# A change to a kernel

A Trainium2 kernel in Tile for eight cores. Each change is traced through the code before it is run; then its result is given, and at the end why.

## The inputs

From the reference program:

~~~python
D_MODEL = 2048
BATCH = 1
SEQ = 256
DEPTH = 1
CHUNK = 64
PLE_DIM = 256
D_FF = 5632
DN_HEADS = 16
DN_HEAD_DIM = 128
DN_WIDTH = DN_HEADS * DN_HEAD_DIM
DN_CONV = 4
SB_HEADS = 16
SB_HEAD_DIM = 128
SB_WIDTH = SB_HEADS * SB_HEAD_DIM
SB_BLOCK = 128
IN_WIDTH = 4 * DN_WIDTH + 2 * DN_HEADS + 3 * SB_WIDTH + 2 * D_MODEL
NORM_EPS = 1e-6
L2_EPS = 1e-6
kernel_name = "hybrid_deltanet_stickbreaking_macaron_block"
_drawn_inputs = setup_float32
def setup_float32(seed: int = 0) -> dict:
    key = jax.random.key(0)
    ks = jax.random.split(key, 32)
    L, D = DEPTH, D_MODEL
    def w(k, shape, fan_in):
        return jax.random.normal(k, shape, jnp.float32) * (fan_in ** -0.5)
    def gain(k, n):
        return 1.0 + 0.02 * jax.random.normal(k, (L, n), jnp.float32)
    dt = jnp.exp(jax.random.uniform(ks[20], (L, DN_HEADS), jnp.float32,
                                    minval=math.log(1e-3), maxval=math.log(1e-1)))
    return {
        "x": jax.random.normal(ks[0], (BATCH, SEQ, D), jnp.float32),
        "p": jax.random.normal(ks[1], (L, BATCH, SEQ, PLE_DIM), jnp.float32),
        "ffn1_norm_pre": gain(ks[2], D),
        "ffn1_w_gate": w(ks[3], (L, D, D_FF), D),
        "ffn1_w_up": w(ks[4], (L, D, D_FF), D),
        "ffn1_w_down": w(ks[5], (L, D_FF, D), D_FF),
        "ffn1_norm_post": gain(ks[6], D),
        "mix_norm_pre": gain(ks[7], D),
        "w_in": w(ks[8], (L, D, IN_WIDTH), D),
        "dn_conv_w": w(ks[9], (L, DN_CONV, 3 * DN_WIDTH), DN_CONV),
        "dn_A_log": jnp.log(jax.random.uniform(ks[10], (L, DN_HEADS), jnp.float32, minval=1.0, maxval=16.0)),
        "dn_dt_bias": dt + jnp.log(-jnp.expm1(-dt)),
        "dn_out_norm": gain(ks[11], DN_HEAD_DIM),
        "w_branch_dn": w(ks[12], (L, DN_WIDTH, D), DN_WIDTH),
        "w_branch_sb": w(ks[13], (L, SB_WIDTH, D), SB_WIDTH),
        "w_out": w(ks[14], (L, D, D), D),
        "mix_norm_post": gain(ks[15], D),
        "ffn2_norm_pre": gain(ks[16], D),
        "ffn2_w_gate": w(ks[17], (L, D, D_FF), D),
        "ffn2_w_up": w(ks[18], (L, D, D_FF), D),
        "ffn2_w_down": w(ks[19], (L, D_FF, D), D_FF),
        "ffn2_norm_post": gain(ks[21], D),
        "ple_norm_pre": gain(ks[22], D),
        "ple_w_gate": w(ks[23], (L, D, D), D),
        "ple_w_proj": w(ks[24], (L, PLE_DIM, D), PLE_DIM),
        "ple_norm_post": gain(ks[25], D),
    }
def setup_float32(seed=0):
    import zlib
    import numpy as np
    out = dict(_drawn_inputs(seed))
    spreads = {}
    factors = {'ffn1_norm_pre': 3.777,
     'ffn1_norm_post': 5.432,
     'mix_norm_pre': 3.091,
     'dn_out_norm': 17.883,
     'mix_norm_post': 12.123,
     'ffn2_norm_pre': 24.178,
     'ffn2_norm_post': 35.697,
     'ple_norm_pre': 34.348,
     'ple_norm_post': 23.066}
    for name, (base, spread) in spreads.items():
        noise = np.random.default_rng([zlib.crc32(name.encode()), seed]).standard_normal(out[name].shape)
        drawn = base * np.exp(spread * noise) if base else spread * noise
        out[name] = __import__('jax').numpy.asarray(drawn.astype(out[name].dtype))
    for name, factor in factors.items():
        out[name] = (out[name] * factor).astype(out[name].dtype)
    return out
def setup_inputs():
    return {k: jnp.asarray(v).astype(jnp.bfloat16) for k, v in setup_float32(0).items()}
~~~

## The kernel

This version passes the check below. Parts that the changes do not touch are left out, as marked.

~~~python
import contextlib
import math
import ml_dtypes
import numpy as np
from concourse import bass, mybir
BF = mybir.dt.bfloat16
F32 = mybir.dt.float32
F16 = mybir.dt.float16
AF = mybir.ActivationFunctionType
ALU = mybir.AluOpType
AX = mybir.AxisListType
RG = [list(range(8))]
# ... lines 13 to 18 left out
NSLOT = 11
# ... lines 20 to 35 left out
def _constants():
# ... lines 37 to 47 left out
    for lv in range(7):
        s = 1 << lv
        mats.append((r // (2 * s) == c // (2 * s)) & ((r // s) % 2 == 1) & ((c // s) % 2 == 0))
    return np.concatenate([np.asarray(m, np.float32) for m in mats], axis=1).astype(ml_dtypes.bfloat16)
class Flow:
    def __init__(self, **free):
        self.t, self.lt, self.ev, self.gens, self.n = 0.0, 0.0, {}, [], 0
        self.clock = {}
        self.free = {k: [0.0] * v for k, v in free.items()}
    def spawn(self, prio, gen):
        self.gens.append([prio, self.n, gen, max(self.t, self.lt), None])
        self.n += 1
    def fire(self, name, dt=0.0):
        self.ev[name] = max(self.t, self.lt) + dt
    def rel(self, pool, n=1):
        self.free[pool] += [max(self.t, self.lt)] * n
    def op(self, eng, dur):
        end = max(self.clock.get(eng, 0.0), self.lt + 0.15) + dur
        self.clock[eng] = self.lt = end
# ... lines 67 to 79 left out
    def run(self):
        while self.gens:
# ... lines 82 to 91 left out
            if best[4] is not None and best[4][0] == "acq":
# ... lines 93 to 104 left out
            elif y[0] == "prio":
# ... lines 106 to 129 left out
def sy():
    yield ("sy",)
def z(dt):
    yield ("z", dt)
def ev(name):
    yield ("ev", name)
def acq(pool, n=1):
    yield ("acq", pool, n)
def pe(us):
    yield ("pe", us)
def prio(p):
    yield ("prio", p)
def _select():
    m = np.zeros((8, 32, 4), np.float32)
    for c in range(8):
        for k in range(2):
            m[c, 2 * c + k, k] = -1.0
            m[c, 16 + 2 * c + k, 2 + k] = 1.0
    return m.reshape(256, 4)
def kernel(tc, ins, outs):
# ... lines 150 to 156 stand in the diff
        cst = ent(tc.sbuf_pool(name="cst", bufs=1))
# ... lines 158 to 174 stand in the diff
        gnames = ["ffn1_norm_pre", "ffn1_norm_post", "mix_norm_pre", "mix_norm_post", "ffn2_norm_pre", "ffn2_norm_post", "ple_norm_pre"]
        gr = cst.tile([128, 128], BF, name="gr")
        warm = cst.tile([128, 128], BF, name="warm")
        V.memset(warm[:], 0.0)
        V.memset(gr[:], 0.0)
        cdram = nc.inline_tensor(_constants(), name="kconst")
# ... lines 181 to 187 left out
        xn = [wtile([128, D]) for _ in range(2)]
# ... lines 189 to 194 left out
        dtz = cst.tile([128, 4], BF, name="dtz")
        alog = cst.tile([128, 2], BF, name="alog")
        sel = cst.tile([32, 4], F32, name="sel")
# ... lines 198 to 201 left out
        V.memset(dtz[:], 0.0)
# ... lines 203 to 206 left out
        def wdma(out, in_, mb):
# ... lines 208 to 210 left out
            chain.append(d)
            Loader.td = max(Loader.td, fl.t) + mb * 3.2
        def colblock(name, src, cn, wait=True):
            yield from acq("w")
# ... lines 215 to 221 left out
        def halfblock(name, w, n):
            yield from acq("w")
# ... lines 224 to 230 left out
        def rowblock(name, w, r0, nr):
            yield from acq("w")
# ... lines 233 to 241 left out
        def done(name):
            W[name][1] -= 1
            if W[name][1] == 0:
                fl.rel("w")
# ... lines 246 to 251 left out
        def downblock(i, n):
            yield from acq("w")
# ... lines 254 to 266 left out
        def small_loads():
# ... lines 268 to 277 left out
            G.dma_start(out=dtz[:, 2:4], in_=ins["dn_dt_bias"][0, bass.ds(gp * 2, 2)].partition_broadcast(128))
            G.dma_start(out=sel[:], in_=sdram[bass.ds(gp * 32, 32), :])
# ... lines 280 to 310 left out
        identh = cst.tile([128, 128], F16, name="identh")
        g0 = cst.tile([128, 16], F32, name="g0")
        onesf = cst.tile([128, 128], F32, name="onesf")
        trif = cst.tile([128, 128], F32, name="trif")
# ... lines 315 to 320 left out
        eA = cst.tile([128, 2], F32, name="eA")
        V.memset(onesf[:], 1.0)
        for xp in xpad:
            V.memset(xp[:, :, 0:3], 0.0)
        hid = []
        for b in range(2):
# ... lines 327 to 359 stand in the diff
            yield from ev("consts")
            V.tensor_copy(trif[:], tri_le)
            A.activation(eA[:], alog[:], AF.Exp)
            fl.fire("dg")
# ... lines 364 to 371 stand in the diff
            pT = act.tile([128, 2, 256], BF, name="pT")
            V.tensor_copy(pT[:].rearrange("p k t -> p (k t)"), pps[:, 0:512])
            yield from pe(4 * MM)
            yield from sy()
            for b in range(2):
# ... lines 377 to 383 stand in the diff
            return gT[:, k * 16:(k + 1) * 16].unsqueeze(2).to_broadcast([128, 16, 16])
        def first_norm(b):
            xh, xh2 = wtile([128, 1024], F16), wtile([128, 1024], F16)
            ss = tmp.tile([128, 2], F32, name="ss", tag="ss")
            with fl.off():
                A.activation(xh[:, 0:1024], xn[b][:, 0:1024], AF.Square, accum_out=ss[:, 0:1])
            V.tensor_tensor_reduce(xh2[:], xn[b][:, 1024:2048], xn[b][:, 1024:2048], 1.0, 0.0, ALU.mult, ALU.add, accum_out=ss[:, 1:2])
# ... lines 391 to 393 left out
            V.tensor_reduce(r[:], ss[:], axis=AX.X, op=ALU.add)
            A.activation(r[:], r[:], AF.Ln, bias=EPS, scale=1.0 / D)
            A.activation(r[:], r[:], AF.Exp, scale=-0.5)
            yield from sy()
            uT = act.tile([128, 16, 128], F16, name="uT", tag=f"uT{b}")
            with fl.off():
                A.activation(xh2[:], xn[b][:, 1024:2048], AF.Copy, scale=r[:])
# ... lines 401 to 408 stand in the diff
                if q == 0:
                    V.tensor_tensor(uT[:, 0:8], tp[:].rearrange("p (j t) -> p j t", j=8), g0[:, 0:8].unsqueeze(2).to_broadcast([128, 8, 128]), op=ALU.mult)
# ... lines 411 to 417 stand in the diff
        def ag(dst, src, b, pat="R p f -> S p R f"):
            with tc.collective(replica_groups=RG, shared_outs=[dst], sems=1, stream=b) as cc:
                (s,) = cc.sems
                inc = cc.remote_dma_broadcast_einops(dst, src, remote_sem=s, repeat=pat)
                cc.wait_inc(s, inc, acquire=[dst])
        def a2a(dst, src, b):
# ... lines 424 to 436 left out
        def swiglu(b, name, out_ap, g_ps, u_ps, shape, pool="acc"):
            yield from acq("sg")
            e = tmp.tile(shape, F32, name="sg", tag="sg")
            yield from sigmoid(e[:], g_ps)
            V.tensor_tensor(e[:], e[:], g_ps, op=ALU.mult)
            yield from sy()
            V.tensor_tensor(out_ap, e[:], u_ps, op=ALU.mult)
            fl.rel("sg")
            fl.rel(pool)
            fl.fire(name)
        def swiglu_tail(b, name, hd, ps, pool):
            yield from acq("sg")
            u = tmp.tile([64, 128], F32, name="ut", tag="ut", bufs=1)
            e = tmp.tile([64, 128], F32, name="sg", tag="sg")
            with fl.off():
                A.copy(u[:], ps[64:128, 0:128])
            yield from sigmoid(e[:], ps[0:64, 0:128])
            V.tensor_tensor(e[:], e[:], ps[0:64, 0:128], op=ALU.mult)
            yield from sy()
            V.tensor_tensor(hd[0:64, 5, :], e[:], u[:], op=ALU.mult)
            fl.rel("sg")
            fl.rel(pool)
            fl.fire(name)
# ... lines 460 to 463 left out
        def ffn_gu(i, b, rhs):
            hd = hid[b]
            yield from ev(f"gate{i}0")
            yield from acq("acc")
            ps = accb()
            for m in range(2):
                yield from gu_mm(ps[:, m * 128:(m + 1) * 128], W[f"gate{i}0"][0], m, rhs)
            yield from ev(f"up{i}0")
            for m in range(2):
                yield from gu_mm(ps[:, 256 + m * 128:256 + (m + 1) * 128], W[f"up{i}0"][0], m, rhs)
            fl.spawn(-6 + b, swiglu(b, f"hid{i}{b}0", hd[:, 0:2, :], ps[:, 0:256].rearrange("p (m t) -> p m t", m=2), ps[:, 256:512].rearrange("p (m t) -> p m t", m=2), [128, 2, 128]))
            done(f"gate{i}0")
# ... lines 476 to 482 stand in the diff
                    w[n] = W[f"{k}{i}{n + 1}"][0]
            def half_mm(ps_ap, w, c0, js, first, last):
                for j in js:
                    T.matmul(ps_ap, w[j // 8][:, j % 8, c0:c0 + 128], rhs(j), start=j == 0 and (first or not early), stop=j == 15 and (last or not early))
                    yield ("pe", MM)
# ... lines 488 to 492 left out
            def pair(ps, js):
                for m in range(2):
                    yield from half_mm(ps[:, m * 128:(m + 1) * 128], wg, m * 128, js, m == 0, False)
                    yield from half_mm(ps[:, 256 + m * 128:256 + (m + 1) * 128], wu, m * 128, js, False, m == 1)
            def single(ps, js):
# ... lines 498 to 513 stand in the diff
                for (mm, end), ps in zip(parts, banks):
                    yield from mm(ps, range(8, 16))
# ... lines 516 to 524 stand in the diff
                for k in ("gate", "up"):
                    done(f"{k}{i}{n + 1}")
        def row_out(nk, lhsT, rhs, ready=None, after=None):
            dp = act.tile([128, 8, 256], BF, name="dp", tag="dpart", bufs=2)
            dv = dp[:].rearrange("p s (j t) -> p j s t", j=16)
            for q in range(4):
                if ready:
                    yield from ready(q)
                yield from acq("acc")
                ps = accb()
# ... lines 535 to 541 left out
                fl.rel("acc")
# ... lines 543 to 545 left out
        def down(i, b):
            dp = act.tile([128, 8, 256], BF, name="dp", tag="dpart", bufs=2)
            dv = dp[:].rearrange("p s (j t) -> p j s t", j=16)
            def mm(ps, q, ks):
                w = W[f"down{i}{q}"][0]
                for k in ks:
                    for jj in range(4):
                        T.matmul(ps[:, jj * 128:(jj + 1) * 128], w[:, k, jj * 128:(jj + 1) * 128], hid[b][:, k, :], start=k == 0 and jj == 0, stop=k == 4 and jj == 3)
                        yield ("pe", MM)
            def end(ps, q):
                A.copy(dv[:, 4 * q:4 * q + 4], ps[:].rearrange("p (j s t) -> p j s t", j=4, s=8))
                fl.rel("acc")
                done(f"down{i}{q}")
            for k in (0, 1, 3):
                yield from ev(f"hid{i}{b}{k}")
            ks = (0, 1, 2, 3, 5, 4)
            early = []
            for q in range(2):
                yield from ev(f"down{i}{q}")
                yield from acq("acc")
                early.append(accb())
                yield from mm(early[q], q, ks[:5])
            yield from ev(f"hid{i}{b}2")
            for q in range(4):
                if q < 2:
                    yield from mm(early[q], q, ks[5:])
                    end(early[q], q)
                else:
                    yield from ev(f"down{i}{q}")
                    yield from acq("acc")
                    ps = accb()
                    yield from mm(ps, q, ks)
                    end(ps, q)
            return dp
        hh_sum = [None] * 2
        def h_square(b):
            yield from ev("h")
            sq = tmp.tile([128, 16, 16], F32, name="sq", tag=f"nfg{b}", bufs=1)
            A.activation(sq[:], h[:, b], AF.Square)
# ... lines 585 to 597 stand in the diff
            yield from prio(-3)
            a2a(rv[:], dp[:], b)
# ... lines 600 to 607 stand in the diff
            yield from sy()
            f = fp[:, 0:256].rearrange("p (j t) -> p j t", j=16)
            t3 = tmp.tile([128, 3, 16, 16], BF, name="t3", tag=f"nt3{b}", bufs=1)
            hn = tmp.tile([128, 16, 16], F32, name="hn", tag=f"nhn{b}", bufs=1)
            fn = tmp.tile([128, 16, 16], F32, name="fn", tag=f"nfn{b}", bufs=1)
            fg = tmp.tile([128, 16, 16], F32, name="fg", tag=f"nfg{b}", bufs=1)
            V.tensor_tensor(fg[:], f, gain(kpost), op=ALU.mult)
            with fl.off():
                A.activation(t3[:, 0], f, AF.Square)
            yield from sy()
            with fl.off():
# ... lines 619 to 630 stand in the diff
            yield from sy()
            r = tmp.tile([128, 16], F32, name="r", tag=f"nr{b}", bufs=1)
            A.activation(r[:], ps[:, 0:16], AF.Ln, bias=EPS, scale=1.0 / D)
            yield from sy()
            A.activation(r[:], r[:], AF.Exp, bias=lnscale, scale=-0.5)
# ... lines 636 to 639 left out
            V.tensor_tensor(q[:], q[:], ps[:, 16:32], op=ALU.add)
# ... lines 641 to 643 left out
            V.tensor_tensor(q[:], q[:], hh_sum[b][:], op=ALU.add)
# ... lines 645 to 653 left out
            V.tensor_tensor(hn[:], hn[:], fn[:], op=ALU.add)
            yield from sy()
            us = tmp.tile([128, 256], F16, name="us", tag=f"nus{b}", bufs=1)
# ... lines 657 to 659 left out
            uT = act.tile([128, 8, 256], F16, name="uT", tag=f"uT{b}")
            ag(uT[:], us[:], b)
            if tj and b == 1:
                fl.fire("last")
                for _ in range(36):
                    T.matmul(ps[:, 0:128], ident, ident, start=True, stop=True)
# ... lines 666 to 672 stand in the diff
            yield from prio(b)
            return uT
        LNH = math.log(0.5)
        LNQ = -0.5 * math.log(128.0)
        skT = act.tile([128, 2, 2, 128], BF, name="skT")
        svt = act.tile([128, 2, 2, 128], BF, name="svt")
        state = act.tile([128, 2, 128], BF, name="state")
        zg, sg, o_src = [None] * 2, [None] * 2, [None] * 2
# ... lines 681 to 689 left out
        def dn_proj(b, rhs):
            def part(nme, i0):
                yield from acq("acc")
                p = accb()
                yield from w_tiles(p, [nme], rhs)
                A.copy(xpad[i0 // 2][:, :, 3 + b * 128:131 + b * 128], p[:, 0:256].rearrange("p (i t) -> p i t", i=2))
                fl.rel("acc")
                fl.fire(f"xpad{i0}{b}")
            yield from part("in1", 2)
            yield from ev("consts")
            yield from acq("acc")
            p3 = accb()
            for j in range(16):
                T.matmul(p3[0:32, 0:128], wba[:, j, :], rhs(j), start=j == 0, stop=j == 15)
                yield ("pe", MM)
# ... lines 705 to 723 stand in the diff
                    T.matmul(dst, dg[:, (i // 2) * 8 + tap * 2 + i % 2, :], xpad[i // 2][:, i % 2, b * 128 + tap:b * 128 + tap + 128], start=tap == 0, stop=tap == 3)
                    yield ("pe", MM)
            def silu(out_ap, ps_ap, e):
                yield from sigmoid(e, ps_ap)
                V.tensor_tensor(out_ap, e, ps_ap, op=ALU.mult)
# ... lines 729 to 735 stand in the diff
                yield from sy()
                A.activation(ya[:], ya[:], AF.Exp, scale=-1.0)
                yield from sy()
                A.activation(ya[:], ya[:], AF.Ln, bias=1.0)
                yield from sy()
                V.scalar_tensor_tensor(y[:], y[:], 0.0, ya[:], op0=ALU.max, op1=ALU.add)
# ... lines 742 to 744 left out
                yield from sy()
                gB = dn.tile([128, 2, 128], F32, name="gB", bufs=1)
                V.tensor_copy(gB[:], g[:].unsqueeze(2).to_broadcast([128, 2, 128]))
                yield from sy()
                beta = st["beta"] = dn.tile([128, 2], F32, name="beta")
# ... lines 750 to 763 stand in the diff
                yield from sy()
                st["dec"] = dec
                fl.fire(key("dec"))
                yield from sy()
                for hh in range(2):
                    V.scalar_tensor_tensor(dec[:, 0, hh, :], gps[:, hh * 128:(hh + 1) * 128], gc[:, hh:hh + 1], mneg, op0=ALU.subtract, op1=ALU.min)
                yield from sy()
                A.activation(dec[:, 0], dec[:, 0], AF.Exp)
                yield from sy()
                ecol = st["ecol"] = dn.tile([128, 2], F32, name="ecol")
                if b == 0:
                    gl = gps.rearrange("p (h t) -> p h t", h=2)[:, :, 127:128]
                    V.tensor_tensor(ecol[:], gl.rearrange("p h o -> p (h o)"), gc[:], op=ALU.subtract)
# ... lines 777 to 779 left out
                else:
                    egB = st["egB"] = dn.tile([128, 2, 128], F32, name="egB", bufs=1)
                    A.activation(egB[:].rearrange("p h t -> p (h t)"), gps, AF.Exp)
                    yield from sy()
                    A.activation(ecol[:], gc[:], AF.Exp)
                    yield from sy()
                    V.tensor_tensor(ecol[:], ecol[:], beta[:], op=ALU.mult)
                    yield from sy()
# ... lines 788 to 798 stand in the diff
                tpk = gps[:, 128:256].bitcast(F16)
                for hh in range(2):
# ... lines 801 to 808 stand in the diff
                    yield from sy()
                fl.fire(key("kcvb"))
            def l2n(a, bias):
                ps = wps if a else qps
                e = dn.tile([128, 256], F32, name=f"sqk{a}", bufs=1)
                rr = dn.tile([128, 256], F32, name=f"rr{a}", bufs=1)
                yield from silu(e[:], ps, e[:])
# ... lines 816 to 824 left out
                V.tensor_tensor(qk[:, a].rearrange("p h t -> p (h t)"), e[:], rr[:], op=ALU.mult)
                yield from sy()
            def q_path():
                yield from ev(f"xpad0{b}")
                for i in (0, 1):
                    yield from conv(i, qps[:, i * 128:(i + 1) * 128])
                yield from l2n(0, LNQ)
                yield from ev(key("k"))
                for hh in range(2):
# ... lines 834 to 847 stand in the diff
            fl.spawn(-5, v_path())
            fl.spawn(-5, q_path())
            yield from l2n(1, 0.0)
            fl.fire(key("k"))
            for hh in range(2):
# ... lines 853 to 861 stand in the diff
                V.tensor_tensor(C[:], M[:], lev[lv].unsqueeze(1).to_broadcast([128, 2, 128]), op=ALU.mult)
                return C
            C = masked(0)
            yield from sy()
            for hh in range(2):
                T.matmul(wps[:, hh * 128:(hh + 1) * 128], C[:, hh, :], identh[:], start=True, stop=True)
            yield from pe(2 * MM)
            Z, X = dn.tile([128, 2, 128], F16, name="Z"), dn.tile([128, 2, 128], F16, name="X")
            V.tensor_tensor(Z[:], idb, wps.rearrange("p (h t) -> p h t", h=2), op=ALU.subtract)
# ... lines 871 to 873 left out
            for lv in range(1, 7):
                yield from sy()
                for hh in range(2):
                    T.matmul(wps[:, hh * 128:(hh + 1) * 128], C[:, hh, :], Z[:, hh, :], start=True, stop=True)
                yield from pe(2 * MM)
                Wt = dn.tile([128, 2, 128], F16, name="W")
                A.activation(Wt[:].rearrange("p h t -> p (h t)"), wps, AF.Copy, scale=-1.0)
                yield from sy()
                for hh in range(2):
                    T.matmul(zps[:, hh * 128:(hh + 1) * 128], X[:, hh, :], Wt[:, hh, :], start=True, stop=True)
                if lv < 6:
                    for hh in range(2):
                        T.matmul(a1ps[:, hh * 128:(hh + 1) * 128], Wt[:, hh, :], X[:, hh, :], start=True, stop=False)
                        T.matmul(a1ps[:, hh * 128:(hh + 1) * 128], identh[:], X[:, hh, :], start=False, stop=True)
                yield from pe(2 * MM)
                ZN = dn.tile([128, 2, 128], F16, name="Z")
                V.tensor_tensor(ZN[:].rearrange("p h t -> p (h t)"), Z[:].rearrange("p h t -> p (h t)"), zps, op=ALU.add)
                Z = ZN
                if lv < 6:
                    X = dn.tile([128, 2, 128], F16, name="X")
                    with fl.off():
                        A.copy(X[:].rearrange("p h t -> p (h t)"), a1ps)
# ... lines 896 to 898 left out
            kc, vb = st["kc"], st["vb"]
            if b == 1:
                yield from ev("state")
                for hh in range(2):
                    T.matmul(wps[:, hh * 128:(hh + 1) * 128], kc[:, hh, :], Z[:, hh, :], start=True, stop=True)
                yield from pe(2 * MM)
                wT = dn.tile([128, 2, 128], F16, name="wT", bufs=1)
                A.activation(wT[:].rearrange("p h t -> p (h t)"), wps, AF.Copy, scale=-1.0)
                yield from sy()
            ups = zps
            for hh in range(2):
                T.matmul(ups[:, hh * 128:(hh + 1) * 128], Z[:, hh, :], vb[:, hh, :], start=True, stop=b == 0)
                if b == 1:
                    T.matmul(ups[:, hh * 128:(hh + 1) * 128], wT[:, hh, :], state[:, hh, :], start=False, stop=True)
# ... lines 913 to 916 left out
            yield from ev(key("att"))
            ops_ = wps
            for hh in range(2):
                if b == 1:
                    T.matmul(ops_[:, hh * 128:(hh + 1) * 128], state[:, hh, :], st["qg"][:, hh, :], start=True, stop=False)
                T.matmul(ops_[:, hh * 128:(hh + 1) * 128], vn[:, hh, :], st["att"][:, hh, :], start=b == 0, stop=True)
            if b == 0:
                for hh in range(2):
                    T.matmul(vps[:, hh * 128:(hh + 1) * 128], kc[:, hh, :], vn[:, hh, :], start=True, stop=True)
            yield from pe(4 * MM)
            osq = dn.tile([128, 256], BF, name="osq", tag="sq0", bufs=1)
            A.activation(osq[:], ops_, AF.Square)
            yield from sy()
            if b == 0:
                with fl.off():
                    A.copy(state[:].rearrange("p h t -> p (h t)"), vps)
                    fl.fire("state")
            yield from sy()
            T.matmul(qps, ones, osq[:], start=True, stop=True)
            yield from pe(2 * MM)
            orr = dn.tile([128, 256], F32, name="orr", tag="rr1", bufs=1)
            A.activation(orr[:], qps, AF.Ln, scale=1.0 / 128.0, bias=EPS)
            yield from sy()
            A.activation(orr[:], orr[:], AF.Exp, scale=-0.5)
            yield from sy()
            o1 = dn.tile([128, 256], F32, name="o1", bufs=1)
# ... lines 943 to 965 stand in the diff
            yield from pe(2 * len(blocks) * MM)
            l = dn.tile([128, 512], F32, name="sbl", bufs=1)
            A.activation(l[:, 0:n], zps[:, 0:n], AF.Abs)
            yield from sy()
            A.activation(l[:, 0:n], l[:, 0:n], AF.Exp, scale=-1.0)
# ... lines 971 to 973 left out
            V.scalar_tensor_tensor(l[:, 0:n], zps[:, 0:n], 0.0, l[:, 0:n], op0=ALU.max, op1=ALU.add)
# ... lines 975 to 982 left out
            V.tensor_tensor(l[:, 0:n], zps[:, 0:n], l[:, 0:n], op=ALU.subtract)
            yield from sy()
            for kb in blocks:
                T.matmul(bps[:, kb * 256:(kb + 1) * 256], tri_gt, spm[:, kb * 256:(kb + 1) * 256], start=True, stop=kb == b)
                if kb < b:
                    T.matmul(bps[:, 0:256], ones, spm[:, 256:512], start=False, stop=True)
            yield from pe(2 * len(blocks) * MM)
            V.tensor_tensor(l[:, 0:n], l[:, 0:n], bps[:, 0:n], op=ALU.subtract)
            yield from sy()
            Aw = dn.tile([128, 512], F16, name="Aw", bufs=1)
# ... lines 993 to 995 left out
            V.tensor_tensor(dgv, dgv, mk, op=ALU.mult)
            yield from sy()
            for hh in range(2):
                for kb in blocks:
                    T.matmul(zps[:, hh * 128:(hh + 1) * 128], svt[:, kb, hh, :], Aw[:, (kb * 2 + hh) * 128:(kb * 2 + hh + 1) * 128], start=kb == 0, stop=kb == b)
# ... lines 1001 to 1007 stand in the diff
            p1 = accb()
            yield from w_tiles(p1, ["in3", "in4"], rhs)
            sqT = dn.tile([128, 2, 128], BF, name="sqT", bufs=1)
            A.activation(sqT[:].rearrange("p h t -> p (h t)"), p1[:, 0:256], AF.Copy, scale=128.0 ** -0.5)
            A.copy(skT[:, b], p1[:, 256:512].rearrange("p (h t) -> p h t", h=2))
            fl.rel("acc")
            yield from acq("acc")
            p2 = accb()
# ... lines 1016 to 1018 left out
            fl.rel("acc")
            return sqT, svT
        def z_proj(b, rhs):
            yield from acq("acc")
            p = accb()
            yield from w_tiles(p, ["in6"], rhs)
            def finish():
                yield from acq("sg")
                s = tmp.tile([128, 256], F32, name="sg", tag="sg")
# ... lines 1028 to 1030 left out
                fl.rel("acc")
                fl.rel("sg")
                fl.fire(f"z{b}")
            fl.spawn(-1, finish())
        def gate_proj(b, rhs):
            yield from acq("acc")
            p = accb()
            yield from w_tiles(p, ["in7", "in8"], rhs)
            def finish():
                yield from acq("sg")
                s = tmp.tile([128, 512], F32, name="sg", tag="sg")
                sg[b] = act.tile([128, 512], F16, name="sgate", bufs=2)
                yield from sigmoid(s[:], p[:], sg[b][:])
                fl.rel("acc")
                fl.rel("sg")
                fl.fire(f"gate{b}")
            fl.spawn(-1, finish())
        def mixer_out(b):
            t = [None, None]
            def branch(s, nme, event):
# ... lines 1051 to 1058 left out
                yield from acq("acc")
                ps = accb()
# ... lines 1061 to 1065 left out
                fl.fire(f"br{s}{b}")
                yield from ev(f"gate{b}")
                t[s] = act.tile([128, 256], F32, name="mt", tag=f"mt{s}")
                V.tensor_tensor(t[s][:], ps[:, 0:256], sg[b][:, s * 256:(s + 1) * 256], op=ALU.mult)
                fl.rel("acc")
                yield from sy()
                fl.fire(f"t{s}{b}")
            yield from prio(-1)
            fl.spawn(-1, branch(1, "brsb", f"osb{b}"))
# ... lines 1075 to 1077 left out
            V.tensor_tensor(mg[:].rearrange("p m t -> p (m t)"), t[0][:], t[1][:], op=ALU.add)
# ... lines 1079 to 1084 left out
        def ple(b, u4):
# ... lines 1086 to 1088 left out
            yield from prio(-1)
            yield from acq("w", 2)
# ... lines 1091 to 1095 left out
            yield from acq("acc")
            ps = accb()
# ... lines 1098 to 1101 left out
            yield from acq("sg")
            s = tmp.tile([128, 256], F32, name="sg", tag="sg")
# ... lines 1104 to 1106 left out
            fl.rel("acc")
# ... lines 1108 to 1115 left out
            fl.rel("sg")
# ... lines 1117 to 1119 left out
            yield from acq("acc", 2)
            hps = [accb(BF, 1024), accb(BF, 1024)]
# ... lines 1122 to 1128 left out
            V.tensor_reduce(tot[:], tall[:, :, 128], axis=AX.X, op=ALU.add)
# ... lines 1130 to 1134 left out
            yield from acq("w")
            ob = wtile([128, 8, 256])
            for q in range(4):
                V.scalar_tensor_tensor(ob[:, 2 * q:2 * q + 2], tall[:, 2 * q:2 * q + 2, 0:128].bitcast(BF), tot[:], hps[q // 2][:, (q % 2) * 512:(q % 2 + 1) * 512].rearrange("p (r c) -> p r c", r=2), op0=ALU.mult, op1=ALU.add)
                S.dma_start(out=outs[0][0, b * 128:(b + 1) * 128, q * 512:(q + 1) * 512], in_=ob[:, 2 * q:2 * q + 2].rearrange("p r c -> p (r c)"))
                yield from sy()
            fl.rel("w")
            fl.rel("acc", 2)
            fl.rel("w", 2)
        def half(b):
# ... lines 1145 to 1148 left out
            yield from prio(-5)
            u1 = yield from first_norm(b)
            yield from prio(b)
            yield from ffn_gu(1, b, lambda j: u1[:, j])
            dp = yield from down(1, b)
            u2 = yield from boundary(b, dp, 1, LNH, 2)
# ... lines 1155 to 1161 stand in the diff
            fl.spawn(-2 + b, sb_core(b, sqT, svT))
            yield from prio(12 + 4 * b)
            yield from z_proj(b, rhs)
            yield from prio(13 + 4 * b)
            yield from gate_proj(b, rhs)
            yield from prio(b)
# ... lines 1168 to 1175 left out
        fl.spawn(-10, loader())
        fl.spawn(0, half(0))
        fl.spawn(1, half(1))
        fl.spawn(-1, h_square(0))
        fl.spawn(-1, h_square(1))
        fl.spawn(-2, gains())
        fl.spawn(-2, dn_consts())
        fl.spawn(-1, ple_proj())
        fl.run()
~~~

## The check

Each version is built for the chip and then run in the instruction-level simulator with its race detector on. The run must end, and the outputs must be finite and agree with the reference within bounds. A version can fail by a data race, a semaphore race, a deadlock, NaN or inf, wrong values, a read of memory that it has not written, or a refusal by the build. The simulator fills memory that was never written with NaN and refuses most reads of bytes that still belong to an earlier tile. Tile gives a tile its slot at its first write; tiles of one tag take their slots in the order in which the code first writes them, while other ready work may be reordered; a deadlock over slots is found when the kernel is built.

## Change 1, to the kernel above

~~~diff
--- before.py
+++ after.py
@@ -150,7 +150,7 @@
     nc = tc.nc
     T, S = nc.tensor, nc.sync
     ET = mybir.EngineType
-    fl = Flow(w=NSLOT, acc=3, sm=2, dn=3, sg=2)
+    fl = Flow(w=NSLOT, acc=2, dn=6, sg=2)
     V, A = Timed(fl, nc.vector, "V"), Timed(fl, nc.scalar, "A")
     with contextlib.ExitStack() as stack:
         ent = stack.enter_context
@@ -158,17 +158,14 @@
         wip = ent(tc.sbuf_pool(name="wip", bufs=NSLOT))
         act = ent(tc.sbuf_pool(name="act", bufs=1))
         tmp = ent(tc.sbuf_pool(name="tmp", bufs=2))
-        acc = ent(tc.psum_pool(name="acc", bufs=3))
+        acc = ent(tc.psum_pool(name="acc", bufs=2))
         dn = ent(tc.sbuf_pool(name="dn", bufs=2))
-        sm = ent(tc.psum_pool(name="sm", bufs=2))
-        dnp = ent(tc.psum_pool(name="dnp", bufs=3))
+        dnp = ent(tc.psum_pool(name="dnp", bufs=6))
         ent(tc.manual_schedule(engines={ET.PE, ET.Activation, ET.DVE, ET.SP}))
         def accb(dt=F32, n=512):
             return acc.tile([128, n], dt, name="accb", tag="accb")
-        def smb(dt=F32, n=512):
-            return sm.tile([128, n], dt, name="smb", tag="smb")
-        def dnb():
-            return dnp.tile([128, 512], F32, name="dnb", tag="dnb")
+        def dnb(dt=F32, n=512):
+            return dnp.tile([128, n], dt, name="dnb", tag="dnb")
         def wtile(shape, dt=BF):
             return wip.tile(shape, dt, name="wi", tag="wi")
         A.preload_act_table_set("natural_log_exp_and_others")
@@ -327,33 +324,33 @@
             hid.append(act.tile([128, 6, 128], BF, name=f"hid{b}"))
             V.memset(hid[b][64:128, 5, :], 0.0)
         def start_consts():
-            wps = smb()
+            wps = dnb()
             for k in range(24):
                 T.matmul(wps[:, 0:128], warm[:], warm[:], start=True, stop=True)
             V.tensor_copy(identh[:], ident)
-            gps0 = smb(BF, 1024)
+            gps0 = dnb(BF, 1024)
             T.transpose(gps0[:, 0:16], gr[0:16, :], ident[0:16, 0:16])
             V.tensor_copy(g0[:], gps0[:, 0:16])
         def gains():
             yield from ev("gains")
-            yield from acq("sm")
-            ps = smb(BF, 1024)
+            yield from acq("dn")
+            ps = dnb(BF, 1024)
             T.transpose(ps[:, 0:128], gr[:], ident)
             for j in range(16):
                 T.transpose(ps[:, 128 + j * 32:128 + (j + 1) * 32], xs[:, j * 128:(j + 1) * 128], ident[0:32, 0:32])
             V.tensor_copy(gT[:], ps[:, 0:128])
             V.tensor_copy(h[:].rearrange("p b j t -> p j b t"), ps[:, 128:640].rearrange("p (j b t) -> p j b t", j=16, b=2))
-            fl.rel("sm")
+            fl.rel("dn")
             yield from pe(17 * MM)
             fl.fire("h", 1.0)
         def dn_consts():
             yield from ev("conv")
-            yield from acq("sm")
-            ps = smb(BF, 1024)
+            yield from acq("dn")
+            ps = dnb(BF, 1024)
             T.transpose(ps[:, 0:24], cwr[:], ident[0:24, 0:24])
             yield from pe(MM)
             V.tensor_copy(cwT[:], ps[:, 0:24])
-            fl.rel("sm")
+            fl.rel("dn")
             for k in range(24):
                 yield from sy()
                 V.tensor_scalar(dg[:, k, :], ident, cwT[:, k:k + 1], None, op0=ALU.mult)
@@ -364,8 +361,8 @@
         def ple_proj():
             yield from ev("ple")
             yield ("z", 15.0)
-            yield from acq("sm", 2)
-            pps, prps = smb(BF, 1024), smb()
+            yield from acq("dn", 2)
+            pps, prps = dnb(BF, 1024), dnb()
             for b in range(2):
                 for k in range(2):
                     T.transpose(pps[:, (k * 2 + b) * 128:(k * 2 + b + 1) * 128], pn[:, b, k * 128:(k + 1) * 128], ident)
@@ -377,7 +374,7 @@
                 for k in range(2):
                     T.matmul(prps[:, b * 256:(b + 1) * 256], pT[:, k, b * 128:(b + 1) * 128], wpj[:, k, :], start=k == 0, stop=k == 1)
             A.copy(prj[:].rearrange("p b c -> p (b c)"), prps[:])
-            fl.rel("sm", 2)
+            fl.rel("dn", 2)
             yield from pe(8 * MM)
             fl.fire("prj", 1.0)
         def gain(k):
@@ -401,8 +398,8 @@
             V.tensor_scalar(xh[:, 0:1024], xn[b][:, 0:1024], r[:], None, op0=ALU.mult)
             yield from sy()
             for q in range(2):
-                yield from acq("acc")
-                tp = accb(F16, 1024)
+                yield from acq("dn")
+                tp = dnb(F16, 1024)
                 for j in range(8):
                     T.transpose(tp[:, j * 128:(j + 1) * 128], (xh2 if q else xh)[:, j * 128:(j + 1) * 128], identh[:])
                 yield from pe(8 * MM)
@@ -411,7 +408,7 @@
                 else:
                     for j in range(8):
                         A.activation(uT[:, 8 + j], tp[:, j * 128:(j + 1) * 128], AF.Copy, scale=g0[:, 8 + j:9 + j])
-                fl.rel("acc")
+                fl.rel("dn")
             fl.rel("w", 3)
             yield from sy()
             return uT
@@ -476,7 +473,7 @@
             done(f"up{i}0")
             wg, wu = [None] * 2, [None] * 2
             early = i == 1 and b == 0
-            pool, bank = ("dn", dnb) if early else ("acc", accb)
+            pools = ["dn", "dn" if early else "acc", "dn"]
             def fetch(n):
                 for k, w in (("gate", wg), ("up", wu)):
                     yield from ev(f"{k}{i}{n + 1}")
@@ -498,16 +495,16 @@
                 yield from half_mm(ps[:, 0:128], wg, 256, js, True, False)
                 yield from half_mm(ps[:, 128:256], wu, 256, js, False, True)
             def end_tail(ps):
-                fl.spawn(-6 + b, swiglu_tail(b, f"hid{i}{b}3", hd, ps, pool))
+                fl.spawn(-6 + b, swiglu_tail(b, f"hid{i}{b}3", hd, ps, pools[0]))
             def end_pair(ps):
-                fl.spawn(-6 + b, swiglu(b, f"hid{i}{b}1", hd[:, 2:4, :], ps[:, 0:256].rearrange("p (m t) -> p m t", m=2), ps[:, 256:512].rearrange("p (m t) -> p m t", m=2), [128, 2, 128], pool))
+                fl.spawn(-6 + b, swiglu(b, f"hid{i}{b}1", hd[:, 2:4, :], ps[:, 0:256].rearrange("p (m t) -> p m t", m=2), ps[:, 256:512].rearrange("p (m t) -> p m t", m=2), [128, 2, 128], pools[1]))
             def end_single(ps):
-                fl.spawn(-6 + b, swiglu(b, f"hid{i}{b}2", hd[:, 4, :], ps[:, 0:128], ps[:, 128:256], [128, 128], pool))
+                fl.spawn(-6 + b, swiglu(b, f"hid{i}{b}2", hd[:, 4, :], ps[:, 0:128], ps[:, 128:256], [128, 128], pools[2]))
             parts = ((tail, end_tail), (pair, end_pair), (single, end_single))
             yield from fetch(0)
             if early:
-                yield from acq(pool, 3)
-                banks = [bank() for _ in parts]
+                yield from acq("dn", 3)
+                banks = [dnb() for _ in parts]
                 for (mm, _), ps in zip(parts, banks):
                     yield from mm(ps, range(8))
                 yield from fetch(1)
@@ -516,9 +513,9 @@
                     end(ps)
             else:
                 yield from fetch(1)
-                for mm, end in parts:
+                for (mm, end), pool in zip(parts, pools):
                     yield from acq(pool)
-                    ps = bank()
+                    ps = dnb() if pool == "dn" else accb()
                     yield from mm(ps, range(16))
                     end(ps)
             for n in range(2):
@@ -585,13 +582,13 @@
             red = tmp.tile([128, 16], F32, name="red", tag=f"nred{b}", bufs=1)
             V.tensor_reduce(red[:], sq[:].rearrange("p j t -> p t j"), axis=AX.X, op=ALU.add)
             yield from sy()
-            yield from acq("acc")
-            ps = accb()
+            yield from acq("dn")
+            ps = dnb()
             T.matmul(ps[:, 0:16], onesf[:], red[:], start=True, stop=True)
             hh_sum[b] = tmp.tile([128, 16], F32, name="hh", tag=f"nhh{b}", bufs=1)
             yield from pe(0.12)
             V.tensor_copy(hh_sum[b][:], ps[:, 0:16])
-            fl.rel("acc")
+            fl.rel("dn")
             fl.fire(f"h{b}")
         def boundary(b, dp, kpost, lnscale, knext, tj=False):
             rv = act.tile([128, 8, 256], BF, name="rv", tag=f"rv{b}")
@@ -600,8 +597,8 @@
             yield ("z", 3.0 if tj else LAT_A2A)
             yield from ev(f"h{b}")
             del fl.ev[f"h{b}"]
-            yield from acq("acc")
-            fp = accb()
+            yield from acq("dn")
+            fp = dnb()
             for k in range(8):
                 T.matmul(fp[:, 0:256], ident, rv[:, k, :], start=k == 0, stop=k == 7)
             yield from pe(16 * MM)
@@ -619,12 +616,12 @@
                 A.activation(t3[:, 2], fg[:], AF.Square)
             V.scalar_tensor_tensor(t3[:, 1], h[:, b], 2.0, fg[:], op0=ALU.mult, op1=ALU.mult)
             yield from sy()
-            fl.rel("acc")
+            fl.rel("dn")
             with fl.off():
                 V.tensor_tensor(hn[:], h[:, b], gain(knext), op=ALU.mult)
                 V.tensor_tensor(fn[:], fg[:], gain(knext), op=ALU.mult)
-            yield from acq("acc")
-            ps = accb()
+            yield from acq("dn")
+            ps = dnb()
             for j in range(16):
                 T.matmul(ps[:, 0:48], ones, t3[:, :, j, :], start=j == 0, stop=j == 15)
             yield from pe(0.8)
@@ -666,7 +663,7 @@
             with fl.off():
                 V.tensor_tensor(fg[:], fg[:], rb, op=ALU.mult)
                 V.tensor_tensor(h[:, b], h[:, b], fg[:], op=ALU.add)
-            fl.rel("acc")
+            fl.rel("dn")
             if not tj:
                 fl.spawn(-1, h_square(b))
             yield ("z", 3.0 if tj else LAT_AG)
@@ -705,19 +702,20 @@
             abT = dn.tile([32, 128], F32, name="abT", bufs=1)
             A.copy(abT[:], p3[0:32, 0:128])
             fl.rel("acc")
-            fl.spawn(-9, dn_core(b, abT))
+            fl.spawn(-9 + b / 2, dn_core(b, abT))
+            if b == 1:
+                yield from prio(14)
             yield from part("in0", 0)
             yield from part("in2", 4)
         def dn_core(b, abT):
             key = lambda n: f"{n}{b}"
             st = {}
             yield from ev("dg")
-            yield from acq("dn", 3)
-            bank = [dnb() for _ in range(3)]
+            yield from acq("dn", 2)
+            bank = [dnb(), dnb()]
             wps, a1ps = bank[0][:, 0:256], bank[0][:, 256:512]
-            zps, vps = bank[1][:, 0:256], bank[1][:, 256:512]
-            qps, gps = bank[2][:, 0:256], bank[2][:, 256:512]
-            T.matmul(zps[:, 0:4], abT[:], sel[:], start=True, stop=True)
+            qps, gps = bank[1][:, 0:256], bank[1][:, 256:512]
+            T.matmul(a1ps[:, 0:4], abT[:], sel[:], start=True, stop=True)
             yield from pe(2 * MM)
             def conv(i, dst):
                 for tap in range(4):
@@ -729,7 +727,7 @@
                 yield from sy()
             def gates():
                 y = dn.tile([128, 4], F32, name="y")
-                V.tensor_tensor(y[:], zps[:, 0:4], dtz[:], op=ALU.add)
+                V.tensor_tensor(y[:], a1ps[:, 0:4], dtz[:], op=ALU.add)
                 yield from sy()
                 ya = dn.tile([128, 4], F32, name="ya")
                 A.activation(ya[:], y[:], AF.Abs)
@@ -750,14 +748,14 @@
                 with fl.off():
                     A.activation(beta[:], y[:, 0:2], AF.Exp, scale=-1.0)
                 yield from sy()
-                T.matmul(zps[:, 4:6], trif[:], g[:], start=True, stop=True)
+                T.matmul(a1ps[:, 4:6], trif[:], g[:], start=True, stop=True)
                 for hh in range(2):
                     T.matmul(gps[:, hh * 128:(hh + 1) * 128], gB[:, hh, :], trif[:], start=True, stop=True)
                 yield from pe(10 * MM)
                 gc = dn.tile([128, 2], F32, name="gc")
-                V.tensor_copy(gc[:], zps[:, 4:6])
-                yield from sy()
-                dec = dn.tile([128, 2, 2, 128], F32, name="dec", bufs=1)
+                V.tensor_copy(gc[:], a1ps[:, 4:6])
+                yield from sy()
+                dec = dn.tile([128, 2, 2, 128], F32, name="dec")
                 for hh in range(2):
                     V.scalar_tensor_tensor(dec[:, 1, hh, :], gps[:, hh * 128:(hh + 1) * 128], gc[:, hh:hh + 1], mpos, op0=ALU.subtract, op1=ALU.max)
                 A.activation(dec[:, 1], dec[:, 1], AF.Exp, scale=-1.0)
@@ -788,11 +786,14 @@
                 fl.fire(key("ecol"))
             def v_path():
                 yield from ev(f"xpad4{b}")
+                yield from acq("dn")
+                vps = dnb()
                 for i in (4, 5):
                     yield from conv(i, vps[:, (i - 4) * 128:(i - 3) * 128])
                 e = dn.tile([128, 256], F32, name="sv_", bufs=1)
-                vT = dn.tile([128, 2, 128], BF, name="vT", bufs=1)
-                yield from silu(vT[:].rearrange("p h t -> p (h t)"), vps, e[:])
+                vT = dn.tile([128, 2, 128], BF, name="vT")
+                yield from silu(vT[:].rearrange("p h t -> p (h t)"), vps[:, 0:256], e[:])
+                fl.rel("dn")
                 yield from ev(key("k"))
                 yield from ev(key("ecol"))
                 tpv = gps[:, 0:128].bitcast(BF)
@@ -801,8 +802,8 @@
                     T.transpose(tpk[:, hh * 128:(hh + 1) * 128], qk[:, 1, hh, :], identh[:])
                     T.transpose(tpv[:, hh * 128:(hh + 1) * 128], vT[:, hh, :], ident)
                 yield from pe(4 * MM)
-                kc = st["kc"] = dn.tile([128, 2, 128], F16, name="kc", bufs=1)
-                vb = st["vb"] = dn.tile([128, 2, 128], BF, name="vb", bufs=1)
+                kc = st["kc"] = dn.tile([128, 2, 128], F16, name="kc")
+                vb = st["vb"] = dn.tile([128, 2, 128], BF, name="vb")
                 for hh in range(2):
                     V.tensor_scalar(kc[:, hh, :], tpk[:, hh * 128:(hh + 1) * 128], st["ecol"][:, hh:hh + 1], None, op0=ALU.mult)
                     V.tensor_scalar(vb[:, hh, :], tpv[:, hh * 128:(hh + 1) * 128], st["beta"][:, hh:hh + 1], None, op0=ALU.mult)
@@ -834,14 +835,14 @@
                     T.matmul(qps[:, hh * 128:(hh + 1) * 128], qk[:, 1, hh, :], qk[:, 0, hh, :], start=True, stop=True)
                 yield from pe(2 * MM)
                 yield from ev(key("ecol"))
-                att = st["att"] = dn.tile([128, 2, 128], F16, name="att", bufs=1)
+                att = st["att"] = dn.tile([128, 2, 128], F16, name="att")
                 V.tensor_tensor(att[:], qps.rearrange("p (h t) -> p h t", h=2), st["dec"][:, 0], op=ALU.mult)
                 if b == 1:
                     yield from sy()
                     qg = st["qg"] = dn.tile([128, 2, 128], F16, name="qg", bufs=1)
                     V.tensor_tensor(qg[:], qk[:, 0], st["egB"][:], op=ALU.mult)
                 fl.fire(key("att"))
-            qk = dn.tile([128, 2, 2, 128], F16, name="qk", bufs=1)
+            qk = dn.tile([128, 2, 2, 128], F16, name="qk")
             fl.spawn(-8, gates())
             for i in (2, 3):
                 yield from conv(i, wps[:, (i - 2) * 128:(i - 1) * 128])
@@ -853,9 +854,14 @@
                 T.matmul(wps[:, hh * 128:(hh + 1) * 128], qk[:, 1, hh, :], qk[:, 1, hh, :], start=True, stop=True)
             yield from pe(2 * MM)
             yield from ev(key("dec"))
-            M = dn.tile([128, 2, 128], F16, name="M", bufs=1)
+            M = dn.tile([128, 2, 128], F16, name="M")
             for hh in range(2):
                 V.scalar_tensor_tensor(M[:, hh, :], wps[:, hh * 128:(hh + 1) * 128], st["beta"][:, hh:hh + 1], st["dec"][:, 1, hh, :], op0=ALU.mult, op1=ALU.mult)
+            if b == 1:
+                yield from ev("core0")
+            yield from acq("dn")
+            bank.append(dnb())
+            zps, vps = bank[2][:, 0:256], bank[2][:, 256:512]
             idb = ident.unsqueeze(1).to_broadcast([128, 2, 128])
             def masked(lv):
                 C = dn.tile([128, 2, 128], F16, name="C")
@@ -943,23 +949,25 @@
             V.tensor_tensor(o1[:], ops_, orr[:], op=ALU.mult)
             yield from sy()
             fl.rel("dn", 3)
+            fl.fire(f"core{b}")
             yield from ev(key("z"))
             V.tensor_tensor(o_src[b][0][:], o1[:], zg[b][:], op=ALU.mult)
             yield from sy()
             fl.fire(f"odn{b}")
         def sb_core(b, sqT, svT):
-            yield from acq("sm")
-            tps = smb(BF, 1024)
+            yield from acq("dn")
+            tps = dnb(BF, 1024)
             for hh in range(2):
                 T.transpose(tps[:, hh * 128:(hh + 1) * 128], svT[:, hh, :], ident)
             A.copy(svt[:, b].rearrange("p h t -> p (h t)"), tps[:, 0:256])
             yield from sy()
-            fl.rel("sm")
+            fl.rel("dn")
             yield from pe(2 * MM)
             blocks = list(range(b + 1))
             n = len(blocks) * 256
-            yield from acq("sm", 2)
-            zps, bps = smb(), smb()
+            yield from acq("dn", b + 1)
+            zps = dnb()
+            bps = dnb() if b else zps[:, 256:512]
             for kb in blocks:
                 for hh in range(2):
                     T.matmul(zps[:, (kb * 2 + hh) * 128:(kb * 2 + hh + 1) * 128], skT[:, kb, hh, :], sqT[:, hh, :], start=True, stop=True)
@@ -1001,7 +1009,7 @@
             yield from pe(2 * len(blocks) * MM)
             A.copy(o_src[b][1][:], zps[:, 0:256])
             yield from sy()
-            fl.rel("sm", 2)
+            fl.rel("dn", b + 1)
             fl.fire(f"osb{b}", 0.6)
         def sb_proj(b, rhs):
             yield from acq("acc")
@@ -1155,7 +1163,7 @@
             o_src[b] = [act.tile([128, 256], BF, name="osrc", tag=f"osrc{s}", bufs=2) for s in range(2)]
             uv = u2[:].rearrange("p r (j t) -> p j r t", j=16)
             rhs = lambda j: uv[:, j]
-            yield from prio(10 + 4 * b)
+            yield from prio(10 + b / 2)
             yield from dn_proj(b, rhs)
             yield from prio(11 + 4 * b)
             sqT, svT = yield from sb_proj(b, rhs)
~~~

### Trace

1. Hunks in order.
   - `Flow(acc=2, dn=6)` replaces acc=3, sm=2, dn=3. The PSUM pools follow: `acc` 2 and `dnp` 6, with `smb` gone and `dnb` taking a dtype.
   - `start_consts`, `gains`, `dn_consts` and `ple_proj` move from `sm` to `dn`.
   - `first_norm`, `h_square` and `boundary` move from `acc` to `dn`.
   - `ffn_gu` gets `pools`, with a pool chosen per part.
   - `dn_proj` and `half` change priorities.
   - `dn_core` takes 2 banks first, a third after `ev("core0")` for b=1, and `v_path` takes its own. The gate scalars move from `zps` to `a1ps`. Seven `dn` tags lose `bufs=1`.
   - `core{b}` is fired.
   - `sb_core` takes 1 bank, then `b + 1`.

2. PSUM space. Tiles are [128,512] F32 or [128,1024] in 2 bytes, so 2 KiB each, one bank. 2 + 6 = 8 banks, and the Trainium skill's PSUM page gives 8 per partition. It fits exactly.

3. Names. `smb` is gone; every printed use is changed. `bank`/`pool` in `ffn_gu` become `dnb`, `pools[i]` and the loop's `pool`. `end_tail` releases pools[0], `end_pair` pools[1] and `end_single` pools[2]. For early, three `dn` are taken and all three entries are "dn". Otherwise the order is dn, acc, dn, matching the acquisition. Counts balance.

4. `dn_core` counts: `acq("dn", 2)`, later `acq("dn")`, end `fl.rel("dn", 3)`. `v_path` takes and releases one of its own after `silu`, its last use of `vps`; inside it `vps` is a local. The outer `zps, vps` are bound before the first printed use in the Z step. `gates` now uses only `a1ps` and `gps`, bound at the start.

5. Can the gate scalars in bank 0 be damaged? `T.matmul(a1ps[:, 0:4], ...)` is issued before the k convolution into `wps`. A start matmul clears bits, not data, so columns 256 to 259 survive until the `y` add. Columns 260 and 261 are read into `gc` before `dec` fires, and the first inverse-level write to `a1ps` follows `ev(key("dec"))`. The data is safe.

6. The reverse question: `T.matmul(a1ps[:, 4:6], trif...)` has start=True in the bank where the k convolution accumulates taps 0 to 3. If it fell between two taps, the cleared bits would make the next tap overwrite. The convolution is 8 matmuls issued by `dn_core` at -9 (or -8.5), and `xpad2` was fired before the spawn. The gates sit at -8, and before that matmul they run the add, Abs, Exp, Ln, max-add, the unseen lines, the `gB` copy and the beta Exp, each with a `sy` and at least 0.15 in `op`. Eight taps at one MM come first in emission, and PE executes in emission order. Not an interleave on the printed figures: `dn_core`'s priority comes before the gates' at every tap.

7. `qps` with `gps` has the same form. For b=0, `q_path` waits for `xpad00`, which follows 32 projection matmuls; for b=1, `yield from prio(14)` pushes it further back. That pairing existed in bank 2 before, but its timing moves. Residual risk only.

8. Can bank acquisition lock? Core 0 holds 2, core 1 holds 2, the two `v_path`s at most 1 each: six. Each `v_path` waits for `xpad4` before its acq, then needs only `conv` and `silu` to release. So core 0 gets its third. Core 1 waits for `core0`, which fires after the release of 3. `sb_core` takes its second set at once, holding none. For b=1 it needs 2: available after core 0 finishes. `boundary`, `first_norm` and `h_square` hold one and release on their own. No cycle appears.

9. `acc` with two slots: `down` takes `early[0]`, then `early[1]`. If down(0) and down(1) each held one, neither could get the second. Under three slots this could not happen. For b=1 to reach `down`, its remaining gate/up parts (2 + 4 + 2 tiles × 16 = 128 matmuls) must be issued, at priority 1. down(0), at priority 0, issues 20 matmuls and then asks for its second slot. The gap requires `down{i}1` to be missing while whatever is left of that stretch, once down(0) asks for its second slot, is issued. One down block is about 0.7 MB, roughly 2.3 in `wdma`'s model, while 128 matmuls take several µs. Unlikely, but not excluded by a line.

10. While down(0) holds both slots it waits for `hid{i}02`, whose bank is `dn`, with its own release; its matmuls were already issued. The `pair` of b=1 waits on `acc` holding nothing. `ple` takes 2 atomically. Those waits end.

11. Single-slot SBUF tags under overlapping cores. `sv_`, `sqk`, `rr` and `gB` keep `bufs=1`; a first write emitted inside the other core's live range would stall an in-order queue. Core 1 is spawned after core 0's in0, in2, then its own in1 and ba: about 112 matmuls later, so core 0's `l2n(1)` and gates are past. Core 1's q and v inputs come at priority 14. `rr1` returns as core 0's `orr` at the end of six inverse levels, well after core 1's early `l2n(1)`. `Z`, `X`, `W`, `C` follow `core0`. Values that live across (`qk`, `dec`, `M`, `kc`, `vb`, `att`, `vT`) now have two slots.

12. `sb_core`: the bodies were serialised by two `sm` slots; `sbl` and `Aw` are single. sb_core(1) follows sb_proj(1) at 15, behind z, gate and the rest of dn_proj(1), hundreds of matmuls after sb_core(0), and needs two banks.

13. For b=0 `bps = zps[:, 256:512]`. Its single matmul has start and stop, so clearing bits leaves the scores intact. The subtraction reads one PSUM operand. The later output overwrites columns 0 to 255 after their reads, in tracked order. Correct.

14. SBUF growth: dec 2 KiB, qk 1 KiB, five tiles at 0.5 KiB, 5.5 KiB in all; the total cannot be formed from the printed lines.

15. Forecast: no certain fault stands. The riskiest new access is the start matmul in `a1ps` beside the k taps, closed by `dn_core`'s priority over the gates; next comes the two-slot `acc` in `down`, held off by what is left of b=1's 128 matmuls. A pass is the likeliest result, with deadlock the main alternative.

Verdict before the run: it passes the check (chance of passing: 70 in 100).

### Result

The version deadlocked.

~~~text
concourse.bass_interp.DeadlockException: Deadlock detected!
Tile oall_2623 (needed by I-2624, InstRemoteDMABroadcastHostgenTriggerAnt from kernel.py::416) is waiting for a slot of tag 'oall0' of pool 'act' (bufs=1); all of that tag's slots are held by oall_2028.
Tile wi_1886 (needed by I-1887, InstDMACopy from kernel.py::205) is waiting for a slot of tag 'wi' (without tag= or offset=, a tile's tag is its name) of pool 'wip' (bufs=11); all of that tag's slots are held by wi_1037, wi_1081, wi_1141, wi_1179, wi_1226, wi_1293, wi_1624, wi_715, wi_762, wi_971, wi_976.
Tile rr1_1703 (needed by I-1837, InstActivation from kernel.py::122) is waiting for a slot of tag 'rr1' (without tag= or offset=, a tile's tag is its name) of pool 'dn' (bufs=1); all of that tag's slots are held by orr_1826.
If the tiles on a line above must be live at the same time, raise bufs= for their tag or give some of them another tag.
Core 0, ins I-1838, InstMatmult from kernel.py::751 deadlocked waiting for instruction I-1837, InstActivation from kernel.py::122 to complete in instruction I-1838
Core 0, ins I-1839, InstMatmult from kernel.py::753 deadlocked waiting for instruction I-1838, InstMatmult from kernel.py::751 to start in instruction I-1839
Core 0, ins I-1840, InstMatmult from kernel.py::753 deadlocked waiting for instruction I-1839, InstMatmult from kernel.py::753 to start in instruction I-1840
Core 0, ins I-1841, InstActivation from kernel.py::122 deadlocked waiting for instruction I-1837, InstActivation from kernel.py::122 to start in instruction I-1841
Core 0, ins I-1843, InstTensorCopy from kernel.py::122 deadlocked waiting for instruction I-1837, InstActivation from kernel.py::122 to complete in instruction I-1843
Core 0, ins I-1843, InstTensorCopy from kernel.py::122 deadlocked waiting for instruction I-1838, InstMatmult from kernel.py::751 to complete in instruction I-1843
[cut]
~~~

## Trying a fix

The third tile line names the fault: `rr1_1703`, first written by I-1837, waits for the single `rr1` slot, held by `orr_1826`. `l2n` of core 1 calls its tile before core 0 calls `orr`, but its first write is emitted afterwards. ScalarE must run I-1837 before the later `Exp` on `orr`, while the slot needs that `Exp` and the `o1` multiply. I-1838 and the two at 753 are the `a1ps` and `gps` gate matmuls stuck behind it. The `oall0` and `wi` lines are likely consequences; the message is cut. Taking two banks first lets core 1 run `l2n` beside core 0's tail, which three banks at once forbade. The tail can use storage that the other core never claims. `osq` on `sq0` likely repeats the slip with `l2n(0)`. Each core's `dec` is dead there and has two slots.

~~~diff
--- before.py
+++ after.py
@@ -931,5 +931,5 @@
                     T.matmul(vps[:, hh * 128:(hh + 1) * 128], kc[:, hh, :], vn[:, hh, :], start=True, stop=True)
             yield from pe(4 * MM)
-            osq = dn.tile([128, 256], BF, name="osq", tag="sq0", bufs=1)
+            osq = st["dec"][:, 0, 0, :].bitcast(BF)
             A.activation(osq[:], ops_, AF.Square)
             yield from sy()
@@ -941,5 +941,5 @@
             T.matmul(qps, ones, osq[:], start=True, stop=True)
             yield from pe(2 * MM)
-            orr = dn.tile([128, 256], F32, name="orr", tag="rr1", bufs=1)
+            orr = st["dec"][:, 1].rearrange("p h t -> p (h t)")
             A.activation(orr[:], qps, AF.Ln, scale=1.0 / 128.0, bias=EPS)
             yield from sy()
~~~

`M` and `att` have read `dec` before the tail writes it, and each core has its own `dec` slot, so no new slot wait arises. `osq` fits exactly: 128 F32 columns hold 256 BF ones; `orr` takes the other half. No SBUF is added. The open risks are a second stall that this one hid, such as the two `acc` slots in `down` or another single-slot tag, and the view forms. A pass is somewhat likelier than not. Chance of passing: 66 in 100.

The patched version passed the check.

The run confirms that the patched version passes with both tail values in `dec`; it was not run on a chip. In the text on the fix, core 0 and core 1 mean `dn_core(0)` and `dn_core(1)`; the "Core 0" of the message is the NeuronCore. The patch cures the fault and adds no wait between the two `dn_core` instances. It gives up only an early free of the `dec` slot. The `osq` hunk was not tested alone, and its clash on `sq0` rests on left-out lines of `l2n`. `o1` keeps one slot, and its last read follows `ev(key("z"))`, which `core0` does not cover.

## Why change 1 failed

The third tile line follows from a rule given with the check: a slot is taken at the first write, not at the tile() call. So `orr` took the slot although `rr1_1703` was called earlier, and I-1837 then stood in ScalarE's in-order queue ahead of the `Exp` that `orr` still needed. Formerly `acq("dn", 3)` on a pool of 3 kept the second `dn_core` out until the first one's `fl.rel("dn", 3)`, after `orr`'s last read. Now `acq("dn", 2)` of 6 admits it, and `ev("core0")` comes only after `M`.

On a chip. The build stops while the instructions are being ordered, so no program exists and nothing reaches a chip.

The trace in hindsight. Step 11 went wrong. It said "`rr1` returns as core 0's `orr` at the end of six inverse levels, well after core 1's early `l2n(1)`", assuming that core 1 starts soon after core 0.

Its 112 matmuls are an estimate of the lag, not a bound. `half(1)` must first pass its own FFN and `boundary`, and a longer lag pushes core 1's `l2n(1)` towards core 0's tail. The printed code orders nothing between the two: core 1 needs `ev("dg")` and two banks before `l2n(1)`. Asking which event keeps `orr` away from the other core's `rr` would have found none.

Step 8's "No cycle appears" covered PSUM banks only. Step 15's "no certain fault stands" fell with step 11.

Step 9's suspicion, two `acc` slots in `down`, is unchanged in the patched version, so it did not bite in that run. The same holds for the timing-only ordering of step 7.

To carry over. When a bank acquisition that serialised two instances of a routine is loosened, list every tag of the routine that has fewer slots than the instances can now hold at once. For each, find the event or fixed emission order that puts the last use of one instance's tile before the other instance's first write. Where there is none, give the tag another slot or use storage of the instance's own; an estimated time lag guarantees nothing.
